# Initial credit on the semaphores that free buffers in the expert loop and the overflow loop

A Trainium2 kernel in raw Bass, reviewed for correctness before it was run.

## The reference

~~~python
import math
import jax
import jax.numpy as jnp
from jax import lax
import numpy as np
D_MODEL = 1024
BATCH = 1
SEQ = 128
DEPTH = 2
DEC_BATCH = 1
DEC_SEQ = 128
PAST_LEN = 128
GRID_W = 64
ROPE_THETA = 10000.0
NORM_EPS = 1e-6
Q_BLOCK = 128
RET_HEADS = 4
RET_QK_DIM = 64
RET_V_DIM = 64
RET_CHUNK = 128
DIFF_HEADS = 4
DIFF_QK_DIM = 32
DIFF_V_DIM = 2 * DIFF_QK_DIM
MLA_HEADS = 8
MLA_Q_LORA = 256
MLA_KV_LORA = 128
MLA_NOPE_DIM = 64
MLA_ROPE_DIM = 32
MLA_V_DIM = 64
RET_QK_W = RET_HEADS * RET_QK_DIM
RET_V_W = RET_HEADS * RET_V_DIM
DIFF_QK_W = DIFF_HEADS * 2 * DIFF_QK_DIM
DIFF_V_W = DIFF_HEADS * DIFF_V_DIM
MLA_V_W = MLA_HEADS * MLA_V_DIM
MIX_W = RET_V_W + DIFF_V_W + MLA_V_W
IN_SPLITS = (RET_QK_W, RET_QK_W, RET_V_W, RET_V_W, DIFF_QK_W, DIFF_QK_W, DIFF_V_W, MLA_Q_LORA, MLA_KV_LORA, MLA_ROPE_DIM)
IN_W = sum(IN_SPLITS)
N_EXPERTS = 64
TOP_K = 6
N_GROUPS = 8
TOPK_GROUPS = 4
EXPERT_FF = 256
SHARED_FF = 256
ROUTED_SCALE = 2.5
EXPERT_BLOCK = 128
kernel_name = 'hybrid_ret_diff_mla_moe_dit_step'
def rmsnorm(x, gain=None):
    xf = x.astype(jnp.float32)
    y = xf * lax.rsqrt(jnp.mean(xf * xf, axis=-1, keepdims=True) + NORM_EPS)
    if gain is not None:
        y = y * gain.astype(jnp.float32)
    return y.astype(x.dtype)
def swiglu(x, w_gate, w_up, w_down):
    return (jax.nn.silu(x @ w_gate) * (x @ w_up)) @ w_down
def axial_rope_tables(n_tok, dim):
    n_rows = n_tok // GRID_W
    row = jnp.repeat(jnp.arange(n_rows, dtype=jnp.float32), GRID_W)
    col = jnp.tile(jnp.arange(GRID_W, dtype=jnp.float32), n_rows)
    half = dim // 2
    freqs = ROPE_THETA ** (-jnp.arange(0, half, 2, dtype=jnp.float32) / half)
    ar = row[:, None] * freqs[None, :]
    ac = col[:, None] * freqs[None, :]
    ang = jnp.concatenate([ar, ar, ac, ac], axis=-1)
    return jnp.cos(ang), jnp.sin(ang)
def apply_rope(x, cos, sin):
    a, b, c, d = jnp.split(x, 4, axis=-1)
    rot = jnp.concatenate([-b, a, -d, c], axis=-1)
    return x * cos.astype(x.dtype) + rot * sin.astype(x.dtype)
def sweep_queries(fn, qs):
    B, H, L, _ = qs[0].shape
    nb = L // Q_BLOCK
    blocks = tuple(jnp.moveaxis(q.reshape(B, H, nb, Q_BLOCK, q.shape[-1]), 2, 0) for q in qs)
    out = lax.map(lambda t: fn(*t), blocks)
    return jnp.moveaxis(out, 0, 2).reshape(B, H, L, out.shape[-1])
def retention_dir(q, k, v, log_gamma, s0, strict):
    B, H, L, dk = q.shape
    dv = v.shape[-1]
    C = RET_CHUNK
    nc = L // C
    dt = q.dtype
    idx = jnp.arange(C, dtype=jnp.float32)
    dist = idx[:, None] - idx[None, :]
    mask = (dist > 0) if strict else (dist >= 0)
    dmat = jnp.where(mask[None], jnp.exp(dist[None] * log_gamma[:, None, None]), 0.0).astype(dt)
    q_dec = jnp.exp((idx + 1.0)[None, :] * log_gamma[:, None]).astype(dt)
    k_dec = jnp.exp((C - 1.0 - idx)[None, :] * log_gamma[:, None]).astype(dt)
    c_dec = jnp.exp(C * log_gamma).astype(dt)
    qc = q.reshape(B, H, nc, C, dk)
    kc = k.reshape(B, H, nc, C, dk)
    vc = v.reshape(B, H, nc, C, dv)
    scores = jnp.einsum('bhnid,bhnjd->bhnij', qc, kc) * dmat[None, :, None]
    o_inner = jnp.einsum('bhnij,bhnje->bhnie', scores, vc)
    kv = jnp.einsum('bhnjd,bhnje->nbhde', kc * k_dec[None, :, None, :, None], vc)
    def step(s, kv_n):
        return s * c_dec[None, :, None, None] + kv_n, s
    s_fin, s_prev = lax.scan(step, s0.astype(dt), kv)
    o_cross = jnp.einsum('bhnid,nbhde->bhnie', qc * q_dec[None, :, None, :, None], s_prev)
    return (o_inner + o_cross).reshape(B, H, L, dv), s_fin
def retention(q, k, v, log_dec_f, log_dec_b, s0f, s0b):
    lgf = -jnp.exp(log_dec_f.astype(jnp.float32))
    lgb = -jnp.exp(log_dec_b.astype(jnp.float32))
    o_f, s_f = retention_dir(q, k, v, lgf, s0f, False)
    flip = lambda t: jnp.flip(t, axis=2)
    o_b, s_b = retention_dir(flip(q), flip(k), flip(v), lgb, s0b, True)
    return o_f + flip(o_b), s_f, s_b
def diff_attention(q1, q2, k1, k2, v, lam):
    scale = DIFF_QK_DIM ** -0.5
    def block(q1b, q2b):
        s1 = jnp.einsum('bhqd,bhkd->bhqk', q1b, k1).astype(jnp.float32) * scale
        s2 = jnp.einsum('bhqd,bhkd->bhqk', q2b, k2).astype(jnp.float32) * scale
        a = jax.nn.softmax(s1, axis=-1) - lam * jax.nn.softmax(s2, axis=-1)
        return jnp.einsum('bhqk,bhkd->bhqd', a.astype(v.dtype), v)
    return sweep_queries(block, (q1, q2))
def mla_attention(q_nope, q_rope, k_nope, k_rope, v):
    scale = (MLA_NOPE_DIM + MLA_ROPE_DIM) ** -0.5
    def block(qn, qr):
        s = jnp.einsum('bhqd,bhkd->bhqk', qn, k_nope) + jnp.einsum('bhqd,bkd->bhqk', qr, k_rope)
        p = jax.nn.softmax(s.astype(jnp.float32) * scale, axis=-1)
        return jnp.einsum('bhqk,bhkd->bhqd', p.astype(v.dtype), v)
    return sweep_queries(block, (q_nope, q_rope))
def token_mixers(h, lw, lam_init, ropes, ctx):
    B, L, _ = h.shape
    offsets = np.cumsum(IN_SPLITS)[:-1].tolist()
    rq, rk, rv, rg, dq, dk, dv, cq, ckv, kpe = jnp.split(h @ lw['w_in'], offsets, axis=-1)
    def heads(t, n):
        return t.reshape(B, L, n, -1).transpose(0, 2, 1, 3)
    rq = heads(rq, RET_HEADS)
    rk = heads(rk, RET_HEADS) * (RET_QK_DIM ** -0.5)
    rv = heads(rv, RET_HEADS)
    if ctx is None:
        s0f = jnp.zeros((B, RET_HEADS, RET_QK_DIM, RET_V_DIM), h.dtype)
        s0b = s0f
    else:
        s0f, s0b = ctx[4], ctx[5]
    o_r, s_f, s_b = retention(rq, rk, rv, lw['ret_decay_fwd'], lw['ret_decay_bwd'], s0f, s0b)
    ret_out = rmsnorm(o_r).transpose(0, 2, 1, 3).reshape(B, L, RET_V_W) * jax.nn.silu(rg)
    dq = dq.reshape(B, L, DIFF_HEADS, 2, DIFF_QK_DIM).transpose(0, 2, 1, 3, 4)
    dk = dk.reshape(B, L, DIFF_HEADS, 2, DIFF_QK_DIM).transpose(0, 2, 1, 3, 4)
    dv = heads(dv, DIFF_HEADS)
    q1, q2, k1, k2 = dq[..., 0, :], dq[..., 1, :], dk[..., 0, :], dk[..., 1, :]
    if ropes is not None:
        cos_d, sin_d = ropes[0]
        q1, q2, k1, k2 = (apply_rope(t, cos_d, sin_d) for t in (q1, q2, k1, k2))
    diff_k = jnp.concatenate([k1, k2], axis=-1)
    if ctx is None:
        diff_k_all, diff_v_all = diff_k, dv
    else:
        diff_k_all = jnp.concatenate([ctx[0], diff_k], axis=2)
        diff_v_all = jnp.concatenate([ctx[1], dv], axis=2)
    lq1, lk1, lq2, lk2 = lw['diff_lambda'].astype(jnp.float32)
    lam = jnp.exp(jnp.sum(lq1 * lk1)) - jnp.exp(jnp.sum(lq2 * lk2)) + lam_init
    o_d = diff_attention(q1, q2, diff_k_all[..., :DIFF_QK_DIM], diff_k_all[..., DIFF_QK_DIM:], diff_v_all, lam)
    diff_out = (rmsnorm(o_d, lw['diff_subln']) * (1.0 - lam_init)).transpose(0, 2, 1, 3).reshape(B, L, DIFF_V_W)
    qm = heads(rmsnorm(cq, lw['mla_q_norm']) @ lw['mla_w_uq'], MLA_HEADS)
    q_nope, q_rope = qm[..., :MLA_NOPE_DIM], qm[..., MLA_NOPE_DIM:]
    ckv = rmsnorm(ckv, lw['mla_kv_norm'])
    if ropes is not None:
        cos_m, sin_m = ropes[1]
        q_rope = apply_rope(q_rope, cos_m, sin_m)
        kpe = apply_rope(kpe, cos_m, sin_m)
    if ctx is None:
        ckv_all, kpe_all = ckv, kpe
    else:
        ckv_all = jnp.concatenate([ctx[2], ckv], axis=1)
        kpe_all = jnp.concatenate([ctx[3], kpe], axis=1)
    S = ckv_all.shape[1]
    kv = (ckv_all @ lw['mla_w_ukv']).reshape(B, S, MLA_HEADS, MLA_NOPE_DIM + MLA_V_DIM).transpose(0, 2, 1, 3)
    k_nope, v_m = kv[..., :MLA_NOPE_DIM], kv[..., MLA_NOPE_DIM:]
    o_m = mla_attention(q_nope, q_rope, k_nope, kpe_all, v_m)
    mla_out = o_m.transpose(0, 2, 1, 3).reshape(B, L, MLA_V_W)
    mix = jnp.concatenate([ret_out, diff_out, mla_out], axis=-1)
    new_ctx = (diff_k, dv, ckv, kpe, s_f, s_b) if ctx is None else None
    return mix, new_ctx
def moe_dispatch(x, eidx, gates, w_gate, w_up, w_down):
    T, D = x.shape
    TK = T * TOP_K
    flat_e = eidx.reshape(-1)
    flat_tok = jnp.repeat(jnp.arange(T, dtype=jnp.int32), TOP_K)
    flat_g = gates.reshape(-1)
    order = jnp.argsort(flat_e)
    se, stok, sg = flat_e[order], flat_tok[order], flat_g[order]
    counts = jnp.zeros((N_EXPERTS,), jnp.int32).at[flat_e].add(1)
    padded = (counts + EXPERT_BLOCK - 1) // EXPERT_BLOCK * EXPERT_BLOCK
    start = jnp.cumsum(counts) - counts
    pend = jnp.cumsum(padded)
    pstart = pend - padded
    dest = pstart[se] + jnp.arange(TK, dtype=jnp.int32) - start[se]
    P = TK + N_EXPERTS * EXPERT_BLOCK
    nblk = P // EXPERT_BLOCK
    buf_tok = jnp.full((P,), T, jnp.int32).at[dest].set(stok)
    buf_g = jnp.zeros((P,), x.dtype).at[dest].set(sg.astype(x.dtype))
    blk_e = jnp.minimum(jnp.searchsorted(pend, jnp.arange(nblk, dtype=jnp.int32) * EXPERT_BLOCK, side='right'), N_EXPERTS - 1)
    xb = jnp.concatenate([x, jnp.zeros((1, D), x.dtype)], axis=0)[buf_tok].reshape(nblk, EXPERT_BLOCK, D)
    def run(args):
        xe, e = args
        return swiglu(xe, w_gate[e], w_up[e], w_down[e])
    yb = lax.map(run, (xb, blk_e)).reshape(P, D)
    return jax.ops.segment_sum(yb * buf_g[:, None], buf_tok, num_segments=T + 1)[:T]
def moe_ffn(h, lw):
    B, L, D = h.shape
    T = B * L
    x = h.reshape(T, D)
    scores = jax.nn.sigmoid((x @ lw['router_w']).astype(jnp.float32))
    sel = scores + lw['router_bias'].astype(jnp.float32)
    grp_score = lax.top_k(sel.reshape(T, N_GROUPS, N_EXPERTS // N_GROUPS), 2)[0].sum(-1)
    _, gidx = lax.top_k(grp_score, TOPK_GROUPS)
    gmask = jnp.any(jnp.arange(N_GROUPS)[None, None, :] == gidx[:, :, None], axis=1)
    sel = jnp.where(jnp.repeat(gmask, N_EXPERTS // N_GROUPS, axis=1), sel, -jnp.inf)
    _, eidx = lax.top_k(sel, TOP_K)
    gates = jnp.take_along_axis(scores, eidx, axis=-1)
    gates = gates / jnp.sum(gates, axis=-1, keepdims=True) * ROUTED_SCALE
    routed = moe_dispatch(x, eidx, gates, lw['exp_w_gate'], lw['exp_w_up'], lw['exp_w_down'])
    shared = swiglu(x, lw['sh_w_gate'], lw['sh_w_up'], lw['sh_w_down'])
    return (routed + shared).reshape(B, L, D)
def trunk_layer(x, cond, lw, lam_init, ropes, ctx):
    mod = (jax.nn.silu(cond) @ lw['w_ada'] + lw['b_ada'])[:, None, :]
    shift1, scale1, gate1, shift2, scale2, gate2 = jnp.split(mod, 6, axis=-1)
    h = rmsnorm(x, lw['norm_mix']) * (1 + scale1) + shift1
    mix, new_ctx = token_mixers(h, lw, lam_init, ropes, ctx)
    x = x + gate1 * (mix @ lw['w_out'])
    h = rmsnorm(x, lw['norm_ffn']) * (1 + scale2) + shift2
    x = x + gate2 * moe_ffn(h, lw)
    return x, new_ctx
def setup_inputs(seed: int = 0) -> dict:
    key = jax.random.key(seed)
    keys = iter(jax.random.split(key, 40))
    def nrm(shape, s):
        return jax.random.normal(next(keys), shape, jnp.float32) * s
    D = D_MODEL
    ret_base = -(5.0 + jnp.arange(RET_HEADS, dtype=jnp.float32)) * math.log(2.0)
    return {
        'x_prompt': nrm((BATCH, SEQ, D), 1.0),
        'x_sample': nrm((DEC_BATCH, DEC_SEQ, D), 1.0),
        'cache_diff_k': nrm((DEC_BATCH, DEPTH, DIFF_HEADS, PAST_LEN, 2 * DIFF_QK_DIM), 1.0),
        'cache_diff_v': nrm((DEC_BATCH, DEPTH, DIFF_HEADS, PAST_LEN, DIFF_V_DIM), 1.0),
        'cache_mla_ckv': nrm((DEC_BATCH, DEPTH, PAST_LEN, MLA_KV_LORA), 1.0),
        'cache_mla_kpe': nrm((DEC_BATCH, DEPTH, PAST_LEN, MLA_ROPE_DIM), 1.0),
        'state_ret_fwd': nrm((DEC_BATCH, DEPTH, RET_HEADS, RET_QK_DIM, RET_V_DIM), 1.0),
        'state_ret_bwd': nrm((DEC_BATCH, DEPTH, RET_HEADS, RET_QK_DIM, RET_V_DIM), 1.0),
        'c': nrm((DEC_BATCH, D), 1.0),
        'c_ctx': nrm((D,), 1.0),
        'w_ada': nrm((DEPTH, D, 6 * D), 0.5 * D ** -0.5),
        'b_ada': nrm((DEPTH, 6 * D), 0.01),
        'norm_mix': 1.0 + nrm((DEPTH, D), 0.02),
        'norm_ffn': 1.0 + nrm((DEPTH, D), 0.02),
        'norm_final': 1.0 + nrm((D,), 0.02),
        'w_in': nrm((DEPTH, D, IN_W), D ** -0.5),
        'ret_decay_fwd': ret_base[None, :] + nrm((DEPTH, RET_HEADS), 0.1),
        'ret_decay_bwd': ret_base[None, :] + nrm((DEPTH, RET_HEADS), 0.1),
        'diff_lambda': nrm((DEPTH, 4, DIFF_QK_DIM), 0.1),
        'diff_subln': 1.0 + nrm((DEPTH, DIFF_V_DIM), 0.02),
        'mla_q_norm': 1.0 + nrm((DEPTH, MLA_Q_LORA), 0.02),
        'mla_w_uq': nrm((DEPTH, MLA_Q_LORA, MLA_HEADS * (MLA_NOPE_DIM + MLA_ROPE_DIM)), MLA_Q_LORA ** -0.5),
        'mla_kv_norm': 1.0 + nrm((DEPTH, MLA_KV_LORA), 0.02),
        'mla_w_ukv': nrm((DEPTH, MLA_KV_LORA, MLA_HEADS * (MLA_NOPE_DIM + MLA_V_DIM)), MLA_KV_LORA ** -0.5),
        'w_out': nrm((DEPTH, MIX_W, D), MIX_W ** -0.5),
        'router_w': nrm((DEPTH, D, N_EXPERTS), D ** -0.5),
        'router_bias': nrm((DEPTH, N_EXPERTS), 0.01),
        'exp_w_gate': nrm((DEPTH, N_EXPERTS, D, EXPERT_FF), D ** -0.5),
        'exp_w_up': nrm((DEPTH, N_EXPERTS, D, EXPERT_FF), D ** -0.5),
        'exp_w_down': nrm((DEPTH, N_EXPERTS, EXPERT_FF, D), EXPERT_FF ** -0.5),
        'sh_w_gate': nrm((DEPTH, D, SHARED_FF), D ** -0.5),
        'sh_w_up': nrm((DEPTH, D, SHARED_FF), D ** -0.5),
        'sh_w_down': nrm((DEPTH, SHARED_FF, D), SHARED_FF ** -0.5),
    }
def reference(x_prompt, x_sample, cache_diff_k, cache_diff_v, cache_mla_ckv, cache_mla_kpe, state_ret_fwd, state_ret_bwd, c, c_ctx, w_ada, b_ada, norm_mix, norm_ffn, norm_final, w_in, ret_decay_fwd, ret_decay_bwd, diff_lambda, diff_subln, mla_q_norm, mla_w_uq, mla_kv_norm, mla_w_ukv, w_out, router_w, router_bias, exp_w_gate, exp_w_up, exp_w_down, sh_w_gate, sh_w_up, sh_w_down):
    n_lat = x_sample.shape[1]
    rope_d = axial_rope_tables(n_lat, DIFF_QK_DIM)
    rope_m = axial_rope_tables(n_lat, MLA_ROPE_DIM)
    xp, xs = x_prompt, x_sample
    ctx_states = []
    for l in range(DEPTH):
        lw = {
            'w_ada': w_ada[l], 'b_ada': b_ada[l], 'norm_mix': norm_mix[l], 'norm_ffn': norm_ffn[l],
            'w_in': w_in[l], 'ret_decay_fwd': ret_decay_fwd[l], 'ret_decay_bwd': ret_decay_bwd[l],
            'diff_lambda': diff_lambda[l], 'diff_subln': diff_subln[l],
            'mla_q_norm': mla_q_norm[l], 'mla_w_uq': mla_w_uq[l], 'mla_kv_norm': mla_kv_norm[l], 'mla_w_ukv': mla_w_ukv[l],
            'w_out': w_out[l], 'router_w': router_w[l], 'router_bias': router_bias[l],
            'exp_w_gate': exp_w_gate[l], 'exp_w_up': exp_w_up[l], 'exp_w_down': exp_w_down[l],
            'sh_w_gate': sh_w_gate[l], 'sh_w_up': sh_w_up[l], 'sh_w_down': sh_w_down[l],
        }
        lam_init = 0.8 - 0.6 * math.exp(-0.3 * l)
        xp, st = trunk_layer(xp, c_ctx[None, :], lw, lam_init, None, None)
        ctx_states.append(st)
        cache_l = (cache_diff_k[:, l], cache_diff_v[:, l], cache_mla_ckv[:, l], cache_mla_kpe[:, l], state_ret_fwd[:, l], state_ret_bwd[:, l])
        xs, _ = trunk_layer(xs, c, lw, lam_init, (rope_d, rope_m), cache_l)
    y_prompt = rmsnorm(xp, norm_final)
    y_sample = rmsnorm(xs, norm_final)
    new_diff_k = jnp.stack([s[0] for s in ctx_states], axis=1)
    new_diff_v = jnp.stack([s[1] for s in ctx_states], axis=1)
    new_mla_ckv = jnp.stack([s[2] for s in ctx_states], axis=1)
    new_mla_kpe = jnp.stack([s[3] for s in ctx_states], axis=1)
    new_ret_fwd = jnp.stack([s[4] for s in ctx_states], axis=1)
    new_ret_bwd = jnp.stack([s[5] for s in ctx_states], axis=1)
    return (y_prompt, y_sample, new_diff_k, new_diff_v, new_mla_ckv, new_mla_kpe, new_ret_fwd, new_ret_bwd)
_drawn_inputs = setup_inputs
def setup_inputs(seed=0):
    import zlib
    import numpy as np
    out = dict(_drawn_inputs(seed))
    spreads = {}
    factors = {'norm_final': 2.858, 'mla_q_norm': 5.228, 'mla_kv_norm': 2.952}
    for name, (base, spread) in spreads.items():
        noise = np.random.default_rng([zlib.crc32(name.encode()), seed]).standard_normal(out[name].shape)
        drawn = base * np.exp(spread * noise) if base else spread * noise
        out[name] = jnp.asarray(drawn.astype(out[name].dtype))
    for name, factor in factors.items():
        out[name] = (out[name] * factor).astype(out[name].dtype)
    return out
~~~

## The kernel before

This version passed the check below.

Parts that the change does not touch are left out, as marked.

~~~python
import math
from contextlib import ExitStack
import numpy as np
import concourse.bass as bass
from concourse import mybir
F32 = mybir.dt.float32
BF16 = mybir.dt.bfloat16
I32 = mybir.dt.int32
U32 = mybir.dt.uint32
ALU = mybir.AluOpType
ACT = mybir.ActivationFunctionType
AX = mybir.AxisListType
P = 128
D = 1024
NC_ = D // P
G = 2
T = G * P
DEPTH = 2
EPS = 1e-6
GRID_W = 64
ROPE_THETA = 10000.0
RET_H, RET_D = 4, 64
DIF_H, DIF_D, DIF_V = 4, 32, 64
MLA_H, MLA_N, MLA_R, MLA_V = 8, 64, 32, 64
MLA_QK = MLA_N + MLA_R
Q_LORA, KV_LORA = 256, 128
IN_W = 2208
E = 64
GROUPS = 8
TOP_G, TOP_K = 4, 6
FF = 256
ROUTED_SCALE = 2.5
CAP = 64
PAIRS = E // 2
CONSTS = ["ident", "ones", "rot_d", "rot_m", "cos_d", "sin_d", "cos_m", "sin_m", "fwd", "bwd", "before", "iota", "cols"]
CO = {n: P * i for i, n in enumerate(CONSTS)}
COL = {"i+1": 0, "C-i": 1, "C-1-i": 2, "i": 3, "eps": 4, "sel": 5}
# ... lines 38 to 82 left out
def trunk(nc, t, out):
    ctx = ExitStack()
    with ctx:
        def sb(name, shape, dt=F32):
            return ctx.enter_context(nc.sbuf_tensor(name, shape, dt))
        def sem(name):
            return ctx.enter_context(nc.semaphore(name))
        RING = 4
# ... lines 91 to 163 left out
        rem = carve(2 * D).rearrange("p (a n) -> p a n", a=2)
        xg = carve(NC_ * P).rearrange("p (c t) -> p c t", c=NC_)
        sact = carve(256)
        hh = carve(256)
# ... lines 168 to 187 left out
        PS = ctx.enter_context(nc.psum_tensor("PS", [P, 8, 512], F32))
# ... lines 189 to 211 left out
        names = """const_in x_in small_in weights_used down_free store_done
# ... lines 213 to 223 left out
            sig_exp routed rank_done pos_ready flag_ready t_h part_a part_d sh_up sh_silu sh_h sh_down
            zeroed sel_ready gated_ready gathered xg_a xg_b silu_ready hid_ready turned hs_ready down_a y_a y_b combined
            t_y y_out_ready act_own dve_own pool_own""".split()
        S = {n: sem(n) for n in names}
        gu_loaded = [sem(f"gu_loaded{j}") for j in range(RING)]
        dn_loaded = [sem(f"dn_loaded{j}") for j in range(RING)]
        ov = [{n: sem(f"over{l}_{n}") for n in
               "w sel gath xg up silu hid turn hs down y comb zz fin".split()} for l in range(DEPTH)]
        items = stream_items()
        number = {it: n for n, it in enumerate(items)}
# ... lines 234 to 244 left out
                dcum[it[2] % RING] += 16
                dloaded[it] = dcum[it[2] % RING]
        UQ, UKV = 2 * MLA_H * MLA_QK, MLA_H * (MLA_N + MLA_V)
        DN_PER = E + 1
        DN0 = 3
        def w_ada_view(it):
            _, l, q = it
            return t["w_ada"][l].rearrange("(p c) n -> p c n", c=NC_)[:, :, q * 512:(q + 1) * 512]
        items_ada = [it for it in items if it[0] == "ada"]
        stores_in_layer = 6
        small_total = 16 * (5 + 4 * DEPTH + DEPTH * 10)
        def ada_at(l, k):
            if l > 0:
                return []
            return [[4, 5], [6, 7], [8, 9], [10, 11], [12, 13], [14, 15], [16, 17, 18], [19, 20], [21, 22, 23], []][k]
        def ada_here(step, l, k):
            for n in ada_at(l, k):
                step(n)
        def projected(eng, l, k, part):
            if part == 0:
                eng.wait_ge(S["proj"], 4 * l + k + 1)
            else:
                eng.wait_ge(S["weights_used"], number[("w_in", l, k)] + 1)
        def k_bank(h):
            return (3, 4, 5, 0, 1, 2, 3, 4)[h]
        def wo_bank(c):
            return (4, 5, 0, 1)[c // 2]
        def pt_before(U):
            return 12 * (U // 4) + (0, 2, 6, 8)[U % 4]
        def half_before(U):
            return pt_before(U) // 2
        def pt_view(b, nk):
            if nk == 2:
                return probT[:, 2 * b:2 * b + 2].rearrange("p m k t -> p (m k) t")
            return probT[:, 4 * b:4 * b + 4, 0, :]
        def pt_tile(m, k, nk):
            return probT[:, m, k, :]
        def chain(eng, own):
            count = [0]
            def link(ins):
                count[0] += 1
                ins.then_inc(own, 1)
                eng.wait_ge(own, count[0])
            told = {}
            def settle(name):
                told[name] = told.get(name, 0) + 1
                eng.wait_ge(S[name], told[name])
            return link, settle
        def over_flag(eng, l):
            eng.wait_ge(S["flag_ready"], l + 1)
            return eng.value_load(flag_i[0:1, l:l + 1], min_val=0, max_val=1)
        OW = 2
        def over_loads(sp, l):
            o = ov[l]
            with sp.If(over_flag(sp, l) > 0):
                sp.wait_ge(S["weights_used"], first_expert[l] + E)
                sp.wait_ge(S["down_free"], DN0 + DN_PER * (l + 1))
                with sp.Fori(0, E) as e:
                    sp.wait_ge(o["comb"], e * OW)
                    for half, name in enumerate(("gate", "up")):
                        sp.dma_start(gu[:, 0, half * NC_ * FF:(half + 1) * NC_ * FF],
                                     t[f"exp_w_{name}"][l, bass.ds(e, 1)].rearrange("e (p c) n -> (e p) (c n)", c=NC_)
                                     ).then_inc(o["w"], 16)
                    sp.dma_start(dn[:, 0].rearrange("p j n -> p (j n)"),
                                 t["exp_w_down"][l, bass.ds(e, 1)].rearrange("e (p j) n -> (e p) (j n)", j=2)
                                 ).then_inc(o["w"], 16)
                sp.wait_ge(o["comb"], E * OW)
        block = ctx.enter_context(nc.Block())
        @block.sync
        def _(sp):
            def load_expert_gu(slot, l, e, shared=False):
                for half, name in enumerate(("gate", "up")):
                    if shared:
                        src = t[f"sh_w_{name}"][l].rearrange("(p c) n -> p (c n)", c=NC_)
                    else:
                        src = t[f"exp_w_{name}"][l, e].rearrange("e (p c) n -> (e p) (c n)", c=NC_)
                    dst = gu[:, slot, half * NC_ * FF:(half + 1) * NC_ * FF]
                    sp.dma_start(dst, src).then_inc(gu_loaded[slot], 16)
            def load_expert_dn(slot, l, e, shared=False):
                if shared:
                    src = t["sh_w_down"][l].rearrange("(p j) n -> p (j n)", j=2)
                else:
                    src = t["exp_w_down"][l, e].rearrange("e (p j) n -> (e p) (j n)", j=2)
                sp.dma_start(dn[:, slot].rearrange("p j n -> p (j n)"), src).then_inc(dn_loaded[slot], 16)
            for l in range(DEPTH):
                for it in items:
                    n = number[it]
                    if it[1] != l and it[0] != "ada" or it[0] == "expert" or (l > 0 and it[0] == "ada"):
                        continue
                    if n >= RING:
                        sp.wait_ge(S["weights_used"], n - RING + 1)
                    slot = n % RING
                    if it[0] == "ada":
                        src = w_ada_view(it)
                        dst = gu[:, slot, :].rearrange("p (c n) -> p c n", c=NC_)
                        sp.dma_start(dst, src).then_inc(gu_loaded[slot], 16)
                    elif it[0] == "w_in":
                        w = min(512, IN_W - 512 * it[2])
                        src = t["w_in"][l].rearrange("(p c) n -> p c n", c=NC_)[:, :, 512 * it[2]:512 * it[2] + w]
                        dst = gu[:, slot, 0:NC_ * w].rearrange("p (c n) -> p c n", c=NC_)
                        sp.dma_start(dst, src).then_inc(gu_loaded[slot], 16)
                    elif it[0] == "w_out":
                        src = t["w_out"][l, 512 * it[2]:512 * it[2] + 512].rearrange("(k p) n -> p k n", p=P)
                        dst = gu[:, slot, :].rearrange("p (k n) -> p k n", k=4)
                        sp.dma_start(dst, src).then_inc(gu_loaded[slot], 16)
                    elif it[0] == "mla":
                        sp.dma_start(gu[:, slot, 0:UQ].rearrange("p (k n) -> p k n", k=2),
                                     t["mla_w_uq"][l].rearrange("(k p) n -> p k n", p=P)).then_inc(gu_loaded[slot], 16)
                        sp.dma_start(gu[:, slot, UQ:UQ + UKV], t["mla_w_ukv"][l]).then_inc(gu_loaded[slot], 16)
                    elif it[0] == "router":
                        sp.dma_start(gu[:, slot, 0:NC_ * E], t["router_w"][l].rearrange("(p c) n -> p (c n)", c=NC_)
                                     ).then_inc(gu_loaded[slot], 16)
                    else:
                        load_expert_gu(slot, l, 0, shared=True)
                        if l > 0:
                            sp.wait_ge(S["down_free"], DN0 + DN_PER * l)
                        load_expert_dn(RING - 1, l, 0, shared=True)
                with sp.Fori(0, E // RING) as m:
                    for q in range(2):
                        for h in range(2):
                            e4 = 2 * q + h
                            sp.wait_ge(S["weights_used"], m * RING + (first_expert[l] + e4 - RING + 1))
                            load_expert_gu(gu_slot(l, e4), l, bass.ds(m * RING + e4, 1))
                        for h in range(2):
                            e4 = 2 * q + h
                            sp.wait_ge(S["down_free"], m * RING + (DN_PER * l + 1 + e4))
                            load_expert_dn(e4, l, bass.ds(m * RING + e4, 1))
                over_loads(sp, l)
        @block.gpsimd
        def _(pool):
            link, _ = chain(pool, S["pool_own"])
            pool.memset(condw[:, :, :], 0.0)
            pool.memset(cr[:, :, :], 0.0).then_inc(S["zeroed"], 1)
            pool.sem_inc(S["down_free"], DN0)
            pool.wait_ge(S["const_in"], 48)
            for l in range(DEPTH):
                if l > 0:
                    pool.wait_ge(S["x_done"], l)
                pool.memset(kpe[:, :, 0:MLA_N], 0.0)
                pool.wait_ge(S["setup_evict_d"], 1)
                pool.wait_ge(S["setup_evict_a"], 1)
                pool.tensor_copy(dkT[:, :, 1, :], ckT[:, l])
                pool.tensor_copy(ckvT[:, 1, :], clT[:, l])
                pool.tensor_copy(kpeT[0:MLA_QK, 1, :], crT[:, l]).then_inc(S["caches_placed"], 1)
                pool.wait_ge(S["x_mid"], l + 1)
                pool.memset(yy, 0.0)
                pool.memset(hs, 0.0)
                pool.memset(wgt[:, E:E + 4, :], 0.0)
                pool.memset(pos[:, E:E + 4, :], -1.0).then_inc(S["zeroed"], 1)
        @block.scalar
        def _(act):
            link, settle = chain(act, S["act_own"])
            A = nc.scalar.activation
            n_small = [0]
            def load(dst, src, s="small_in"):
                act.dma_start(dst, src).then_inc(S[s], 16)
                if s == "small_in":
                    n_small[0] += 1
            for g, name in enumerate(("c_ctx", "c")):
                src = t[name] if name == "c_ctx" else t[name].rearrange("a d -> (a d)")
                load(cond[:, g], src.rearrange("(p c) -> p c", c=NC_), "x_in")
            load(cst[:, :], t["shape_consts"], "const_in")
            x_tok = arena[:, 0:G * D].rearrange("p (g n) -> p g n", g=G)
            load(x_tok[:, 0], t["x_prompt"][0], "const_in")
            load(x_tok[:, 1], t["x_sample"][0], "const_in")
            load(ck[:, :, :, :], t["cache_diff_k"][0].rearrange("l h t d -> t l h d"))
            load(cv[:, :, :, :], t["cache_diff_v"][0].rearrange("l h t d -> t l h d"))
            load(cl[:, :, :], t["cache_mla_ckv"][0].rearrange("l t d -> t l d"))
            act.wait_ge(S["zeroed"], 1)
            load(cr[:, :, MLA_N:], t["cache_mla_kpe"][0].rearrange("l t d -> t l d"))
            for d, name in enumerate(("state_ret_fwd", "state_ret_bwd")):
                for b in range(2):
                    for l in range(DEPTH):
                        load(s0[64 * b:64 * b + 64, l, :, d, :],
                             t[name][0, l].rearrange("(m b) d e -> b d m e", b=2)[b])
            for l in range(DEPTH):
                load(b_ada[:, l], t["b_ada"][l].rearrange("(s p c) -> p s c", p=P, c=NC_))
                load(gains[:, l], t["norm_mix"][l].rearrange("(p c) -> p c", c=NC_))
                load(gains[:, 2 + l], t["norm_ffn"][l].rearrange("(p c) -> p c", c=NC_))
                for dst, src in ((r_bias(l), t["router_bias"][l]), (r_subln(l), t["diff_subln"][l]),
                                 (r_kvn(l), t["mla_kv_norm"][l]), (r_qn(l), t["mla_q_norm"][l]),
                                 (r_lam(l), t["diff_lambda"][l].rearrange("a b -> (a b)")),
                                 (r_dec(l)[:, 0:4], t["ret_decay_fwd"][l]), (r_dec(l)[:, 4:8], t["ret_decay_bwd"][l])):
                    load(dst, src.partition_broadcast(P))
            load(gains[:, 4], t["norm_final"].rearrange("(p c) -> p c", c=NC_))
            assert 16 * n_small[0] == small_total
# ... lines 431 to 482 left out
            for l in range(DEPTH):
# ... lines 484 to 571 left out
                for u in range(4):
                    U = 4 * l + u
# ... lines 574 to 614 left out
                settle("sh_silu")
                g0 = (PAIRS + 1) * l
                act.wait_ge(S["gathered"], 2 * g0 + 1)
                A(xg[:, 0:4], PS[:, 4, :].rearrange("p (c t) -> p c t", c=4), ACT.Copy).then_inc(S["xg_a"], 1)
                with act.Fori(0, PAIRS // 2) as m:
                    for q in range(2):
                        act.wait_ge(S["weights_used"], m * 4 + (first_expert[l] + 2 * q + 2))
                        A(sact, PS[:, 5, 0:FF], ACT.Silu).then_inc(S["silu_ready"], 1)
                        act.wait_ge(S["gathered"], m * 4 + (2 * (g0 + q + 1) + 1))
                        A(xg[:, 0:4], PS[:, 4, :].rearrange("p (c t) -> p c t", c=4), ACT.Copy).then_inc(S["xg_a"], 1)
                        act.wait_ge(S["down_a"], m * 2 + (PAIRS * l + q + 1))
                        A(yy[:, 0:512], PS[:, 7, :], ACT.Copy).then_inc(S["y_a"], 1)
                o = ov[l]
                with act.If(over_flag(act, l) > 0):
                    with act.Fori(0, E) as e:
                        for w in range(OW):
                            act.wait_ge(o["gath"], e * (2 * OW) + (2 * w + 1))
                            A(xg[:, 0:4], PS[:, 4, :].rearrange("p (c t) -> p c t", c=4), ACT.Copy).then_inc(o["xg"], 1)
                            act.wait_ge(o["up"], e * OW + (w + 1))
                            A(sact, PS[:, 5, 0:FF], ACT.Silu).then_inc(o["silu"], 1)
                            act.wait_ge(o["down"], e * (2 * OW) + (2 * w + 1))
                            A(yy[:, 0:512], PS[:, 7, :], ACT.Copy).then_inc(o["y"], 1)
            act.wait_ge(S["x_done"], DEPTH)
# ... lines 638 to 649 left out
        def _(v):
# ... lines 651 to 717 left out
            for l in range(DEPTH):
# ... lines 719 to 833 left out
                for u in range(4):
                    U = 4 * l + u
# ... lines 836 to 941 left out
                            v.wait_ge(S["part_d"], 4 * l + 2 * g + 1)
                v.wait_ge(S["rank_done"], l + 1)
                link(v.tensor_reduce(fl[:, 0:1], PS[:, 4, G * E:G * E + E], AX.X, ALU.max))
                link(ts(fl[:, 1:2], fl[:, 0:1], float(CAP), None, ALU.is_gt))
                v.tensor_copy(flag_i[0:1, l:l + 1], fl[0:1, 1:2]).then_inc(S["flag_ready"], 1)
                settle("flag_ready")
                posv = pos[:, 0:E, :].rearrange("p e g -> p g e")
                link(stt(hit[:, 0:G * E].rearrange("p (g e) -> p g e", g=G),
                         PS[:, 4, 0:G * E].rearrange("p (g e) -> p g e", g=G), 1.0, mask, ALU.add, ALU.mult))
                ts(posv, hit[:, 0:G * E].rearrange("p (g e) -> p g e", g=G), -1.0, None, ALU.add
                   ).then_inc(S["pos_ready"], 1)
                settle("pos_ready")
                v.wait_ge(S["sh_silu"], l + 1)
                tt(shh, shs, PS[:, 6, :].rearrange("p (j t) -> p j t", j=2), ALU.mult).then_inc(S["sh_h"], 1)
                settle("sh_h")
                g0, s0_ = (PAIRS + 1) * l, (PAIRS + 2) * l
                iota2 = bc(bc(cst[:, CO["iota"]:CO["iota"] + CAP], 1, 2), 1, G)
                def pair_of(x, at):
                    return bc(x.rearrange("p e g -> p (e g)")[:, at].rearrange("p (e g) -> p g e", g=G), 3, CAP)
                def one_hot(at):
                    return tt(onehot.rearrange("p g (e s) -> p g e s", e=2), iota2, pair_of(pos, at), ALU.is_equal)
                def gate_it(at):
                    return tt(gated.rearrange("p g (e s) -> p g e s", e=2),
                              onehot.rearrange("p g (e s) -> p g e s", e=2), pair_of(wgt, at), ALU.mult)
                v.wait_ge(S["pos_ready"], l + 1)
                v.wait_ge(S["zeroed"], l + 2)
                one_hot(slice(0, 4)).then_inc(S["sel_ready"], 1)
                v.wait_ge(S["sel_ready"], s0_ + 1)
                gate_it(slice(0, 4)).then_inc(S["gated_ready"], 1)
                v.wait_ge(S["gathered"], 2 * g0 + 2)
                v.wait_ge(S["gated_ready"], g0 + 1)
                one_hot(slice(4, 8)).then_inc(S["sel_ready"], 1)
                v.tensor_copy(xg[:, 4:8], PS[:, 4, :].rearrange("p (c t) -> p c t", c=4)).then_inc(S["xg_b"], 1)
                with v.Fori(0, PAIRS // 2) as m:
                    for q in range(2):
                        v.wait_ge(S["silu_ready"], m * 2 + (PAIRS * l + q + 1))
                        tt(hh, sact, PS[:, 5, FF:2 * FF], ALU.mult).then_inc(S["hid_ready"], 1)
                        v.wait_ge(S["turned"], m * 2 + (PAIRS * l + q + 1))
                        v.tensor_copy(hs, PS[:, 6, :]).then_inc(S["hs_ready"], 1)
                        v.wait_ge(S["sel_ready"], m * 2 + (s0_ + q + 2))
                        gate_it(bass.ds(m * 8 + 4 * (q + 1), 4)).then_inc(S["gated_ready"], 1)
                        v.wait_ge(S["gathered"], m * 4 + (2 * (g0 + q + 1) + 2))
                        v.tensor_copy(xg[:, 4:8], PS[:, 4, :].rearrange("p (c t) -> p c t", c=4)).then_inc(S["xg_b"], 1)
                        v.wait_ge(S["gated_ready"], m * 2 + (g0 + q + 2))
                        one_hot(bass.ds(m * 8 + 4 * (q + 2), 4)).then_inc(S["sel_ready"], 1)
                        v.wait_ge(S["down_free"], m * 4 + (DN0 + DN_PER * l + 1 + 2 * q + 2))
                        v.tensor_copy(yy[:, 512:1024], PS[:, 6, :]).then_inc(S["y_b"], 1)
                o = ov[l]
                with v.If(over_flag(v, l) > 0):
                    with v.Fori(0, E) as e:
                        for w in range(OW):
                            v.wait_ge(o["comb"], e * OW + w)
                            p_ap = pos.rearrange("p e g -> p (e g)")[:, bass.ds(e * 2, 2)]
                            w_ap = wgt.rearrange("p e g -> p (e g)")[:, bass.ds(e * 2, 2)]
                            ts(fl[:, 0:2], p_ap, float(-(CAP + P * w)), None, ALU.add).then_inc(o["zz"], 1)
                            v.wait_ge(o["zz"], e * (2 * OW) + (2 * w + 1))
                            tt(onehot, bc(C("iota"), 1, G), bc(fl[:, 0:2], 2, P), ALU.is_equal).then_inc(o["zz"], 1)
                            v.wait_ge(o["zz"], e * (2 * OW) + (2 * w + 2))
                            tt(gated, onehot, bc(w_ap, 2, P), ALU.mult).then_inc(o["sel"], 1)
                            v.wait_ge(o["gath"], e * (2 * OW) + (2 * w + 2))
                            v.tensor_copy(xg[:, 4:8], PS[:, 4, :].rearrange("p (c t) -> p c t", c=4)).then_inc(o["xg"], 1)
                            v.wait_ge(o["silu"], e * OW + (w + 1))
                            tt(hh, sact, PS[:, 5, FF:2 * FF], ALU.mult).then_inc(o["hid"], 1)
                            v.wait_ge(o["turn"], e * OW + (w + 1))
                            v.tensor_copy(hs, PS[:, 6, :]).then_inc(o["hs"], 1)
                            v.wait_ge(o["down"], e * (2 * OW) + (2 * w + 2))
                            v.tensor_copy(yy[:, 512:1024], PS[:, 6, :]).then_inc(o["y"], 1)
                v.wait_ge(S["combined"], l + 1)
                for c in range(NC_):
                    for g in range(G):
                        tk = slice(g * P, g * P + P)
                        ins = stt(xT[:, c, tk], PS[:, c // 2, (c % 2) * T + g * P:(c % 2) * T + g * P + P],
                                  mod[:, l, 5, c, g:g + 1], xT[:, c, tk], ALU.mult, ALU.add)
                ins.then_inc(S["x_done"], 1)
                settle("x_done")
            norm(2 * DEPTH)
            v.wait_ge(S["t_y"], 2)
            y_tok = arena[:, 0:G * D].rearrange("p (g n) -> p g n", g=G)
            v.tensor_copy(y_tok[:, 1].rearrange("p (t c) -> p c t", c=NC_),
                          PS[:, 2:4, :].rearrange("p b (c t) -> p (b c) t", c=4)).then_inc(S["out_ready"], 1)
            settle("out_ready")
        @block.tensor
        def _(pe):
            mmul = pe.matmul
            def turn(dst, src, parts=P):
                return pe.transpose(dst, src, ident[0:parts, 0:parts])
            pe.wait_ge(S["const_in"], 48)
            x_tok = arena[:, 0:G * D].rearrange("p (g n) -> p g n", g=G)
            for g in range(G):
                for c in range(NC_):
                    ins = turn(PS[:, 2 * g + c // 4, (c % 4) * P:(c % 4) * P + P],
                               x_tok[:, g].rearrange("p (t c) -> p c t", c=NC_)[:, c])
                ins.then_inc(S["turned_x"], 1)
            pe.wait_ge(S["small_in"], small_total)
            for l in range(DEPTH):
                for c in range(2):
                    ins = turn(PS[:, 4, (2 * l + c) * P:(2 * l + c + 1) * P],
                               ck[:, l, 2 * c:2 * c + 2].rearrange("p h d -> p (h d)"))
            ins.then_inc(S["turned_x"], 1)
            for l in range(DEPTH):
                turn(PS[:, 5, l * P:l * P + P], cl[:, l])
            for l in range(DEPTH):
                ins = turn(PS[0:MLA_QK, 5, (2 + l) * P:(3 + l) * P], cr[:, l])
# ... lines 1045 to 1085 left out
            for l in range(DEPTH):
# ... lines 1087 to 1236 left out
                for u in range(4):
                    U = 4 * l + u
# ... lines 1239 to 1310 left out
                        ins = turn(PS[:, 2 * g + c // 4, (c % 4) * P:(c % 4) * P + P], hT[:, c, g * P:g * P + P])
                    ins.then_inc(S["t_h"], 1)
                w = piece(("shared", l, 0)).rearrange("p (u k t j) -> p u k j t", u=2, k=NC_, j=2)
                pe.wait_ge(S["std_ready"], 2 * l + 2)
                for u in range(2):
                    for j in range(2):
                        ins = project(5 + u, j * T, lambda k: w[:, u, k, j], all_tok)
                ins.then_inc(S["weights_used"], 1)
                pe.wait_ge(S["routed"], l + 1)
                mmul(PS[:, 4, 0:E], C("before"), mask[:, 0], start=True, stop=True)
                mmul(PS[:, 4, E:2 * E], C("ones"), mask[:, 0], start=True, stop=False)
                mmul(PS[:, 4, E:2 * E], C("before"), mask[:, 1], start=False, stop=True)
                mmul(PS[:, 4, 2 * E:3 * E], C("ones"), mask[:, 0], start=True, stop=False)
                mmul(PS[:, 4, 2 * E:3 * E], C("ones"), mask[:, 1], start=False, stop=True).then_inc(S["rank_done"], 1)
                pe.wait_ge(dn_loaded[RING - 1], dloaded[("shared", l, 0)])
                pe.wait_ge(S["sh_h"], l + 1)
                pe.wait_ge(S["part_a"], 6 * l + 6)
                wd = dn[:, RING - 1].rearrange("p j (t c) -> p j c t", c=NC_)
                for c in range(NC_):
                    for j in range(2):
                        ins = mmul(PS[:, c // 2, (c % 2) * T:(c % 2) * T + T], wd[:, j, c], shh[:, j],
                                   start=(j == 0 and c % 2 == 0), stop=False, skip_group_check=True)
                ins.then_inc(S["down_free"], 1)
                g0 = (PAIRS + 1) * l
                def gather(half):
                    for c in range(4 * half, 4 * half + 4):
                        for g in range(G):
                            for s in range(3):
                                ins = mmul(PS[:, 4, (c % 4) * P:(c % 4) * P + P], h3[:, g, s, c], onehot[:, g],
                                           start=(g == 0 and s == 0), stop=(g == 1 and s == 2))
                    return ins
                def scatter():
                    for c in range(NC_):
                        ins = mmul(PS[:, c // 2, (c % 2) * T:(c % 2) * T + T], yy.rearrange("p (t c) -> p c t", c=NC_)[:, c],
                                   hs[:, 256:512], start=False, stop=False, skip_group_check=True)
                    return ins
                def turn_pair():
                    for j in range(2):
                        turn(PS[:, 6, j * P:j * P + P], hh.rearrange("p (t j) -> p j t", j=2)[:, j])
                    for g in range(G):
                        ins = turn(PS[:, 6, (2 + g) * P:(3 + g) * P], gated[:, g])
                    return ins
                pe.wait_ge(S["pos_ready"], l + 1)
                pe.wait_ge(S["sel_ready"], (PAIRS + 2) * l + 1)
                gather(0).then_inc(S["gathered"], 1)
                pe.wait_ge(S["xg_a"], g0 + 1)
                gather(1).then_inc(S["gathered"], 1)
                with pe.Fori(0, PAIRS // 2) as m:
                    for q in range(2):
                        pe.wait_ge(S["xg_b"], m * 2 + (g0 + q + 1))
                        pe.wait_ge(S["xg_a"], m * 2 + (g0 + q + 1))
                        pe.wait_ge(S["hid_ready"], m * 2 + (PAIRS * l + q))
                        for h in range(2):
                            pe.wait_ge(gu_loaded[gu_slot(l, 2 * q + h)], m * 32 + loaded_at[("expert", l, 2 * q + h)])
                        guv = [gu[:, gu_slot(l, 2 * q + h), :].rearrange("p (u k n) -> p k u n", u=2, k=NC_) for h in range(2)]
                        for k in range(NC_):
                            for h in range(2):
                                ins = mmul(PS[64 * h:64 * h + 64, 5, :], xg[:, k, 64 * h:64 * h + 64], guv[h][:, k],
                                           start=(k == 0), stop=(k == NC_ - 1))
                                if k == NC_ - 1:
                                    ins.then_inc(S["weights_used"], 1)
                        pe.wait_ge(S["sel_ready"], m * 2 + ((PAIRS + 2) * l + q + 2))
                        gather(0).then_inc(S["gathered"], 1)
                        pe.wait_ge(S["y_a"], m * 2 + (PAIRS * l + q))
                        pe.wait_ge(S["y_b"], m * 2 + (PAIRS * l + q))
                        if q == 0:
                            pe.wait_ge(S["zeroed"], l + 2)
                        scatter()
                        pe.wait_ge(S["hid_ready"], m * 2 + (PAIRS * l + q + 1))
                        pe.wait_ge(S["gated_ready"], m * 2 + (g0 + q + 1))
                        turn_pair().then_inc(S["turned"], 1)
                        pe.wait_ge(S["xg_a"], m * 2 + (g0 + q + 2))
                        gather(1).then_inc(S["gathered"], 1)
                        pe.wait_ge(S["hs_ready"], m * 2 + (PAIRS * l + q + 1))
                        for h in range(2):
                            slot = 2 * q + h
                            pe.wait_ge(dn_loaded[slot], m * 16 + dloaded[("expert", l, slot)])
                        for n in range(2):
                            for j in range(2):
                                for h in range(2):
                                    ins = mmul(PS[64 * h:64 * h + 64, 7 - n, :], hs[:, j * P + 64 * h:j * P + 64 * h + 64],
                                               dn[:, 2 * q + h, j, 512 * n:512 * n + 512], start=(j == 0), stop=(j == 1))
                                    if n == 0 and j == 1 and h == 1:
                                        ins.then_inc(S["down_a"], 1)
                                    if n == 1 and j == 1:
                                        ins.then_inc(S["down_free"], 1)
                pe.wait_ge(S["y_a"], PAIRS * (l + 1))
                pe.wait_ge(S["y_b"], PAIRS * (l + 1))
                scatter()
                o = ov[l]
                pe.wait_ge(S["xg_b"], (PAIRS + 1) * (l + 1))
                with pe.If(over_flag(pe, l) > 0):
                    with pe.Fori(0, E) as e:
                        for w in range(OW):
                            pe.wait_ge(o["sel"], e * OW + (w + 1))
                            pe.wait_ge(o["xg"], e * (2 * OW) + 2 * w)
                            gather(0).then_inc(o["gath"], 1)
                            pe.wait_ge(o["xg"], e * (2 * OW) + (2 * w + 1))
                            gather(1).then_inc(o["gath"], 1)
                            pe.wait_ge(o["xg"], e * (2 * OW) + (2 * w + 2))
                            pe.wait_ge(o["hid"], e * OW + w)
                            pe.wait_ge(o["w"], e * 48 + 48)
                            guv = gu[:, 0, :].rearrange("p (u k n) -> p k u n", u=2, k=NC_)
                            for k in range(NC_):
                                ins = mmul(PS[:, 5, :], xg[:, k], guv[:, k], start=(k == 0), stop=(k == NC_ - 1))
                            ins.then_inc(o["up"], 1)
                            pe.wait_ge(o["hid"], e * OW + (w + 1))
                            pe.wait_ge(o["y"], e * (2 * OW) + 2 * w)
                            turn_pair().then_inc(o["turn"], 1)
                            pe.wait_ge(o["hs"], e * OW + (w + 1))
                            for n in range(2):
                                for j in range(2):
                                    ins = mmul(PS[:, 7 - n, :], hs[:, j * P:j * P + P],
                                               dn[:, 0, j, 512 * n:512 * n + 512], start=(j == 0), stop=(j == 1))
                                ins.then_inc(o["down"], 1)
                            pe.wait_ge(o["y"], e * (2 * OW) + (2 * w + 2))
                            scatter().then_inc(o["comb"], 1)
                mmul(PS[:, 6, 0:2], ident, col("sel", 2), start=True, stop=True).then_inc(S["combined"], 1)
            norm(2 * DEPTH)
            pe.wait_ge(S["h_ready"], NC_ * (2 * DEPTH + 1))
            for g in range(G):
                for c in range(NC_):
                    ins = turn(PS[:, 2 * g + c // 4, (c % 4) * P:(c % 4) * P + P], hT[:, c, g * P:g * P + P])
                ins.then_inc(S["t_y"], 1)
_OUTS = [("y_prompt", (1, P, D)), ("y_sample", (1, P, D)), ("diff_k", (1, DEPTH, DIF_H, P, 2 * DIF_D)),
         ("diff_v", (1, DEPTH, DIF_H, P, DIF_V)), ("mla_ckv", (1, DEPTH, P, KV_LORA)),
         ("mla_kpe", (1, DEPTH, P, MLA_R)), ("ret_fwd", (1, DEPTH, RET_H, RET_D, RET_D)),
         ("ret_bwd", (1, DEPTH, RET_H, RET_D, RET_D))]
def kernel(**inputs):
    import concourse.bacc as bacc
    from concourse.bass_utils import run_bass_kernel_spmd
    nc = bacc.Bacc("TRN2", target_bir_lowering=False, num_devices=1)
    arrays, t, out = {}, {}, {}
    for name, value in [*inputs.items(), ("shape_consts", shape_constants())]:
        a = np.ascontiguousarray(value)
        arrays[f"in_{name}"] = a
        t[name] = nc.dram_tensor(f"in_{name}", a.shape, mybir.dt.from_np(a.dtype), kind="ExternalInput").ap()
    for name, shape in _OUTS:
        out[name] = nc.dram_tensor(f"out_{name}", shape, F32, kind="ExternalOutput").ap()
    trunk(nc, t, out)
    r = run_bass_kernel_spmd(nc, [arrays], core_ids=[0])
    return tuple(r.results[0][f"out_{name}"] for name, _ in _OUTS)
~~~

## The change

In the expert loop and the overflow loop, several waits ask whether a buffer is free, and on the first trip their threshold is zero. The change gives each of these semaphores one starting credit, `BEFORE = 1`, which the Pool engine posts at the start beside the existing `DN0` credit on `down_free`. Every wait on them is raised by the same amount. None of these waits then has a threshold of zero, and the order of the work stays as it was.

~~~diff
--- before.py
+++ after.py
@@ -292,24 +292,25 @@
             return link, settle
         def over_flag(eng, l):
             eng.wait_ge(S["flag_ready"], l + 1)
             return eng.value_load(flag_i[0:1, l:l + 1], min_val=0, max_val=1)
+        BEFORE = 1
         OW = 2
         def over_loads(sp, l):
             o = ov[l]
             with sp.If(over_flag(sp, l) > 0):
                 sp.wait_ge(S["weights_used"], first_expert[l] + E)
                 sp.wait_ge(S["down_free"], DN0 + DN_PER * (l + 1))
                 with sp.Fori(0, E) as e:
-                    sp.wait_ge(o["comb"], e * OW)
+                    sp.wait_ge(o["comb"], e * OW + BEFORE)
                     for half, name in enumerate(("gate", "up")):
                         sp.dma_start(gu[:, 0, half * NC_ * FF:(half + 1) * NC_ * FF],
                                      t[f"exp_w_{name}"][l, bass.ds(e, 1)].rearrange("e (p c) n -> (e p) (c n)", c=NC_)
                                      ).then_inc(o["w"], 16)
                     sp.dma_start(dn[:, 0].rearrange("p j n -> p (j n)"),
                                  t["exp_w_down"][l, bass.ds(e, 1)].rearrange("e (p j) n -> (e p) (j n)", j=2)
                                  ).then_inc(o["w"], 16)
-                sp.wait_ge(o["comb"], E * OW)
+                sp.wait_ge(o["comb"], E * OW + BEFORE)
         block = ctx.enter_context(nc.Block())
         @block.sync
         def _(sp):
             def load_expert_gu(slot, l, e, shared=False):
@@ -375,8 +376,10 @@
             link, _ = chain(pool, S["pool_own"])
             pool.memset(condw[:, :, :], 0.0)
             pool.memset(cr[:, :, :], 0.0).then_inc(S["zeroed"], 1)
             pool.sem_inc(S["down_free"], DN0)
+            for free in [S[n] for n in ("hid_ready", "y_a", "y_b")] + [o[n] for o in ov for n in ("comb", "xg", "hid", "y")]:
+                pool.sem_inc(free, BEFORE)
             pool.wait_ge(S["const_in"], 48)
             for l in range(DEPTH):
                 if l > 0:
                     pool.wait_ge(S["x_done"], l)
@@ -989,9 +992,9 @@
                 o = ov[l]
                 with v.If(over_flag(v, l) > 0):
                     with v.Fori(0, E) as e:
                         for w in range(OW):
-                            v.wait_ge(o["comb"], e * OW + w)
+                            v.wait_ge(o["comb"], e * OW + (w + BEFORE))
                             p_ap = pos.rearrange("p e g -> p (e g)")[:, bass.ds(e * 2, 2)]
                             w_ap = wgt.rearrange("p e g -> p (e g)")[:, bass.ds(e * 2, 2)]
                             ts(fl[:, 0:2], p_ap, float(-(CAP + P * w)), None, ALU.add).then_inc(o["zz"], 1)
                             v.wait_ge(o["zz"], e * (2 * OW) + (2 * w + 1))
@@ -1358,9 +1361,9 @@
                 with pe.Fori(0, PAIRS // 2) as m:
                     for q in range(2):
                         pe.wait_ge(S["xg_b"], m * 2 + (g0 + q + 1))
                         pe.wait_ge(S["xg_a"], m * 2 + (g0 + q + 1))
-                        pe.wait_ge(S["hid_ready"], m * 2 + (PAIRS * l + q))
+                        pe.wait_ge(S["hid_ready"], m * 2 + (PAIRS * l + q + BEFORE))
                         for h in range(2):
                             pe.wait_ge(gu_loaded[gu_slot(l, 2 * q + h)], m * 32 + loaded_at[("expert", l, 2 * q + h)])
                         guv = [gu[:, gu_slot(l, 2 * q + h), :].rearrange("p (u k n) -> p k u n", u=2, k=NC_) for h in range(2)]
                         for k in range(NC_):
@@ -1370,14 +1373,14 @@
                                 if k == NC_ - 1:
                                     ins.then_inc(S["weights_used"], 1)
                         pe.wait_ge(S["sel_ready"], m * 2 + ((PAIRS + 2) * l + q + 2))
                         gather(0).then_inc(S["gathered"], 1)
-                        pe.wait_ge(S["y_a"], m * 2 + (PAIRS * l + q))
-                        pe.wait_ge(S["y_b"], m * 2 + (PAIRS * l + q))
+                        pe.wait_ge(S["y_a"], m * 2 + (PAIRS * l + q + BEFORE))
+                        pe.wait_ge(S["y_b"], m * 2 + (PAIRS * l + q + BEFORE))
                         if q == 0:
                             pe.wait_ge(S["zeroed"], l + 2)
                         scatter()
-                        pe.wait_ge(S["hid_ready"], m * 2 + (PAIRS * l + q + 1))
+                        pe.wait_ge(S["hid_ready"], m * 2 + (PAIRS * l + q + 1 + BEFORE))
                         pe.wait_ge(S["gated_ready"], m * 2 + (g0 + q + 1))
                         turn_pair().then_inc(S["turned"], 1)
                         pe.wait_ge(S["xg_a"], m * 2 + (g0 + q + 2))
                         gather(1).then_inc(S["gathered"], 1)
@@ -1393,38 +1396,38 @@
                                     if n == 0 and j == 1 and h == 1:
                                         ins.then_inc(S["down_a"], 1)
                                     if n == 1 and j == 1:
                                         ins.then_inc(S["down_free"], 1)
-                pe.wait_ge(S["y_a"], PAIRS * (l + 1))
-                pe.wait_ge(S["y_b"], PAIRS * (l + 1))
+                pe.wait_ge(S["y_a"], PAIRS * (l + 1) + BEFORE)
+                pe.wait_ge(S["y_b"], PAIRS * (l + 1) + BEFORE)
                 scatter()
                 o = ov[l]
                 pe.wait_ge(S["xg_b"], (PAIRS + 1) * (l + 1))
                 with pe.If(over_flag(pe, l) > 0):
                     with pe.Fori(0, E) as e:
                         for w in range(OW):
                             pe.wait_ge(o["sel"], e * OW + (w + 1))
-                            pe.wait_ge(o["xg"], e * (2 * OW) + 2 * w)
+                            pe.wait_ge(o["xg"], e * (2 * OW) + (2 * w + BEFORE))
                             gather(0).then_inc(o["gath"], 1)
-                            pe.wait_ge(o["xg"], e * (2 * OW) + (2 * w + 1))
+                            pe.wait_ge(o["xg"], e * (2 * OW) + (2 * w + 1 + BEFORE))
                             gather(1).then_inc(o["gath"], 1)
-                            pe.wait_ge(o["xg"], e * (2 * OW) + (2 * w + 2))
-                            pe.wait_ge(o["hid"], e * OW + w)
+                            pe.wait_ge(o["xg"], e * (2 * OW) + (2 * w + 2 + BEFORE))
+                            pe.wait_ge(o["hid"], e * OW + (w + BEFORE))
                             pe.wait_ge(o["w"], e * 48 + 48)
                             guv = gu[:, 0, :].rearrange("p (u k n) -> p k u n", u=2, k=NC_)
                             for k in range(NC_):
                                 ins = mmul(PS[:, 5, :], xg[:, k], guv[:, k], start=(k == 0), stop=(k == NC_ - 1))
                             ins.then_inc(o["up"], 1)
-                            pe.wait_ge(o["hid"], e * OW + (w + 1))
-                            pe.wait_ge(o["y"], e * (2 * OW) + 2 * w)
+                            pe.wait_ge(o["hid"], e * OW + (w + 1 + BEFORE))
+                            pe.wait_ge(o["y"], e * (2 * OW) + (2 * w + BEFORE))
                             turn_pair().then_inc(o["turn"], 1)
                             pe.wait_ge(o["hs"], e * OW + (w + 1))
                             for n in range(2):
                                 for j in range(2):
                                     ins = mmul(PS[:, 7 - n, :], hs[:, j * P:j * P + P],
                                                dn[:, 0, j, 512 * n:512 * n + 512], start=(j == 0), stop=(j == 1))
                                 ins.then_inc(o["down"], 1)
-                            pe.wait_ge(o["y"], e * (2 * OW) + (2 * w + 2))
+                            pe.wait_ge(o["y"], e * (2 * OW) + (2 * w + 2 + BEFORE))
                             scatter().then_inc(o["comb"], 1)
                 mmul(PS[:, 6, 0:2], ident, col("sel", 2), start=True, stop=True).then_inc(S["combined"], 1)
             norm(2 * DEPTH)
             pe.wait_ge(S["h_ready"], NC_ * (2 * DEPTH + 1))
~~~

## The check

The check is the build for the chip, then a run in the instruction-level simulator with its race detector on. The run must end, and the outputs must be finite and agree with the reference within bounds. The ways it can end:

A. it passes
B. a data race: two accesses to the same memory (SBUF, PSUM or DRAM) that nothing orders, a PSUM bank conflict among them
C. a semaphore race: a wait that different increments can meet, or an increment or clear that is not ordered with a wait and can change what the wait sees
D. deadlock or hang: instructions wait on each other for ever, whether the build finds the cycle, the simulator stops, or the run times out
E. NaN or inf turns up in an output or on the way
F. wrong values: finite, but they differ from the reference by more than the check allows
G. a read of memory that was never written or still holds another tile's data, or an access out of bounds
H. the build refuses the kernel: no space, an operand or instruction that the hardware rules do not allow, or a check of the builder such as low-precision accumulation
I. the chip stops the program with an error

## The review, before the run

The change moves no data and alters no instruction operand. It can break in four ways: a wait left unshifted, a semaphore shifted without a credit, a credit posted too late or behind a blocked wait, or a threshold that another engine's increment can meet.

**Set of semaphores.** Credits go to `hid_ready`, `y_a`, `y_b` and, per layer, to `comb`, `xg`, `hid`, `y`. Every visible wait on these carries `BEFORE`:
- PE has two on `hid_ready`, two each on `y_a` and `y_b`, three on `o["xg"]`, two on `o["hid"]` and two on `o["y"]`.
- The Vector engine has one on `o["comb"]`, and SP has two.
- `sel`, `gath`, `up`, `silu`, `turn`, `hs`, `down`, `zz` and `w` get no credit, and their waits are unshifted.
- No visible `settle` call names a credited semaphore; `settle` counts from one and would be off by one.

**Place of the credit.** The loop of `pool.sem_inc(free, BEFORE)` stands before `pool.wait_ge(S["const_in"], 48)`. Pool waits for nothing before it, so the credits cannot be part of a cycle.

**`hid_ready`.** The first wait is 0+0+0+1 = 1. The Vector engine's first increment needs `silu_ready`, which needs `weights_used`, which comes from PE matmuls after that wait. Only Pool can meet it. The wait before `turn_pair` is 2, so it needs Pool and one Vector increment. After layer 0 the count is 33, and layer 1 starts at 32+1 = 33.

**`y_a` and `y_b`.** The first waits are 1. ScalarE's `y_a` follows `down_a`, and Vector's `y_b` follows `down_free`, both raised by down matmuls later in PE's program. The closing waits are 33 and 65, exactly one credit plus 32 increments per layer. The final `scatter()` cannot pass early.

**`o["xg"]`.** ScalarE and Vector each increment once per window, so four per expert.
- The thresholds at e=0 are 1, 2, 3 for w=0 and 3, 4, 5 for w=1; e=1 starts at 5.
- PE waits between `gather(0)` and `gather(1)`, so the ScalarE increment always comes before the Vector one. No partial threshold is ambiguous.

**`o["y"]`.** The two increments of a window have no mutual order. PE waits for 1 before either and for 3 after both, and never for 2. The next window's first wait, 3, is already met.

**`o["hid"]` and `o["comb"]`.**
- `hid` goes 1, 2, then 2, 3.
- `comb` gets two per expert: Vector waits for 1, 2, then 3 at e=1, and SP waits for 1, then 3, and at the end 64*2+1 = 129. The final count is 1+128 = 129.
- SP therefore still does not overwrite `gu[:, 0]` or `dn[:, 0]` before both windows have scattered.

**Layers and the untaken branch.** The `S` semaphores accumulate over layers and get one credit in total. Each layer's `ov` set is separate and gets its own credit. If the flag is 0, those credits are never waited on, which harms nothing.

**Mixed increments.** Pool plus another engine on one semaphore already exists: `pool.sem_inc(S["down_free"], DN0)`. Here each first wait also orders Pool's credit before the other engine's first increment.

**Buffers and PSUM.** Banks 4 to 7, `xg`, `sact`, `hh`, `hs`, `yy`, `onehot` and `gated` keep their former orderings, because each shifted threshold demands the same real increments. `S["zeroed"]` still guards the memsets of `yy` and `hs` before the first scatter. The start and stop flags, shapes and dtypes are untouched, so numerics are unchanged.

**Names.** `BEFORE`, `S` and `ov` are all defined in `trunk` before the blocks that use them. The comprehension's `o` does not leak.

**Least trust.** The left-out stretches deserve it: an unseen wait on `hid_ready`, `y_a` or `y_b` with an old threshold would pass one increment early. Those stretches belong mostly to attention and routing, where such a wait is unlikely.

Chances: A 93%, B 1%, C 3%, D 1%, E 0.3%, F 0.7%, G 0.3%, H 0.5%, I 0.2%.

Forecast: A.

## The result

The version passed the check.

## Which parts matter

Each of these was run through the same check:

- the change without its part at lines 1374 to 1379 (from `pe.wait_ge(S["y_a"], m * 2 + (PAIRS * l + q))`) of the kernel before: failed with a data race ("RaceCondition: Single-core race (core 0) / READ(arena) without proper synchronization with prior op WRITE(arena) which is DVE instruction #231, but this READ is only synchronized with DVE instructions through #230. / Prior Instruction I-1889 : DVE TensorTensor wait:S[silu_ready]>=R[DVE_tmp_1886] out=[dt.float32@arena_set+6400:[[14656, 128], [1, 256]]] in=[dt.float32@arena_set+6144:[[14656, 128], [1, 256]], dt.float32@PS_set+2816:[[4096, 128], [1, 256]]] op=AluOpType.mult  update:S[hid_ready]++1")
- the change without its part at lines 1397 to 1411 (from `pe.wait_ge(S["y_a"], PAIRS * (l + 1))`) of the kernel before: failed with a data race ("RaceCondition: Single-core race (core 0) / WRITE(arena) without proper synchronization with prior op READ(arena) which is PE instruction #3638, but this WRITE is only synchronized with PE instructions through #3633. / Prior Instruction I-4049 :  PE Matmult wait:S[y_b]>=32 out=[dt.float32@PS_set:[[4096, 128], [1, 256]]] in=[dt.float32@arena_set+6912:[[14656, 128], [1, 256]], dt.float32@arena_set+7168:[[14656, 128], [8, 128]]] start_tensor_calc=False stop_tensor_calc=False tile_size=(128, 128) tile_position=(0, 0) ")
- the change without its part at lines 1417 to 1426 (from `pe.wait_ge(o["hid"], e * OW + (w + 1))`) of the kernel before: passed the check

## Why

Each credited semaphore gains one count from Pool, and every visible wait on it asks for one more. The number of real increments each wait demands is therefore unchanged. The slip to fear is a wait left at its old threshold: the credit then stands in for one real increment, and the wait passes early without hanging.

**Waits inside the expert loop.** The run without the part at lines 1374 to 1379 shows this slip.
- At the first trip of layer 0, the wait before the up matmuls is shifted and asks for 1, which the credit alone meets.
- The old second wait, `m * 2 + (PAIRS * l + q + 1)`, also asks for 1, so it adds nothing.
- `turn_pair()` may then read `hh` before `tt(hh, sact, PS[:, 5, FF:2 * FF], ALU.mult)` has written it.
- The tool names that write: a multiply into the arena that updates `S[hid_ready]`. Its PSUM input at 2816 is 5·512 + 256, the second half of bank 5. `turn_pair` is the only visible reader of `hh`.
- In the full change the second wait asks for 2: Pool's credit and one Vector increment.
- The same part shifts the `y_a` and `y_b` waits before `scatter()`. That run stopped at another race, so it does not test those two separately.

**Closing waits after the loop.** Each layer makes 16·2 = 32 real increments on `y_a` and on `y_b`.
- With the credit, layer 0 ends at 33, and `PAIRS * (l + 1) + BEFORE` asks for 33.
- The run without the part at lines 1397 to 1411 left 32, and left the three `o["xg"]` waits and the first `o["hid"]` wait unshifted too. The last evacuation into `yy` was then not awaited.
- The prior read is a matmul with `wait:S[y_b]>=32`, a literal, while the waits inside the loop depend on `m`. That fits layer 0's closing `scatter()`. Its inputs match `hs[:, 256:512]` (256 columns) and one stride-8 view of `yy`.
- The writer is not printed. The matmul that raises `down_a` is followed by four more down matmuls, so the scatter's first matmul is the fifth after it, and 3638 − 3633 = 5. If waits and the loop's branch carry no PE number of their own, this fits the ScalarE copy into `yy[:, 0:512]`.

**Credit against real increments.** At the first trip, Vector's increment of `hid_ready` needs `silu_ready`, which needs up matmuls that come after PE's first wait. `y_a` and `y_b` rise only after down matmuls that come later in PE's program. Each first wait can thus be met by Pool alone, and Pool posts before `pool.wait_ge(S["const_in"], 48)`, where nothing blocks it.

**First scatter.** It needs no real `y_a` or `y_b`, because `yy` and `hs` are memset and `pe.wait_ge(S["zeroed"], l + 2)` orders that.

**Overflow loop.** The run without the part at lines 1417 to 1426 passed. That part holds the second `o["hid"]` wait and both `o["y"]` waits. By reading, the old `w + 1` would be met by the credit at the first window, and the old `2 * w + 2` by the credit and one half of `yy`. Both would be early if the branch ran. The likeliest reason for the pass is that no expert took more than `CAP` tokens and the `If` was skipped; the flag's value is not shown. The arithmetic for `comb`, `xg`, `hid` and `y` therefore rests on reading.

**Not run.** Not run: the change without the Pool credits. PE's first wait on `hid_ready` would stand before the up matmuls that Vector's increment depends on, and it would never be met. Also not run: the change without the shifts of the `comb` waits in SP and Vector, or without the shift of the first `hid_ready` wait. The evidence does not show that the kernel needed the credits, since the version before also passed.

## On a chip

The pass does not show that the overflow branch works on a chip: a run without three of its shifted waits passed too, so inputs that fill an expert past `CAP` could meet waits this check may never have reached. The PSUM page of the Trainium skill warns that an increment on a sequencer instruction does not signal that earlier engine work is complete. By the code that is harmless here, since the credits vouch for no data and the memsets of `yy` and `hs` are covered by `zeroed`.

## The review in hindsight

The forecast was right. The deciding step was to list every visible wait on each credited semaphore and then count to the end: "The closing waits are 33 and 65, exactly one credit plus 32 increments per layer. The final `scatter()` cannot pass early." The run with the closing waits left at their old thresholds failed with a race on a read that fits that scatter.

The step on `hid_ready`, "The wait before `turn_pair` is 2, so it needs Pool and one Vector increment", is borne out by the other failing run, where the old threshold left the read of `hh` unordered with its write. The review also named the mechanism, saying that an unseen wait with an old threshold "would pass one increment early".

One real gap is in how it treated the untaken branch: "If the flag is 0, those credits are never waited on, which harms nothing." That is true for the verdict. It leaves unsaid that the overflow waits would then not be tested at all, so a pass would not confirm the counts worked out for `xg`, `y`, `hid` and `comb`. The passing run with three of those waits left unshifted points that way. `with pe.If(over_flag(pe, l) > 0)` and the comparison with `CAP` show that the branch depends on the data.

## What to carry to other kernels

When a semaphore gets a starting credit, raise every wait on it, including the ones after the loop. A wait left behind does not hang; the credit replaces one real increment and the wait passes early, which both failing runs reported as a data race. Count the credit plus all real increments against the last wait of each loop. A pass says little about waits under a data-dependent branch, as the passing run with three overflow waits left unshifted suggests, so work those out by hand.
